# A change to a kernel

A Trainium2 kernel in Tile. Each change is traced through the code before it is run; then its result is given, and at the end why.

## The inputs

From the reference program:

~~~python
D_MODEL = 1024
BATCH = 1
SEQ = 512
DEPTH = 2
POOL_WINDOWS = (2, 4, 8, 16)
N_POOL_GROUPS = len(POOL_WINDOWS)
POOL_WIDTH = D_MODEL
POOL_GROUP = POOL_WIDTH // N_POOL_GROUPS
SSD_EXPAND = 2
SSD_INNER = SSD_EXPAND * D_MODEL
SSD_HEAD_DIM = 64
SSD_HEADS = SSD_INNER // SSD_HEAD_DIM
SSD_GROUPS = 4
SSD_HEADS_PER_GROUP = SSD_HEADS // SSD_GROUPS
SSD_STATE = 128
SSD_CONV = 5
SSD_CHUNK = 128
SSD_CONV_CH = SSD_INNER + 2 * SSD_GROUPS * SSD_STATE
N_BRANCHES = 2
D_FF = 2816
FFN_CONV = 3
ALPHA = (2 * DEPTH) ** 0.25
BETA = (8 * DEPTH) ** -0.25
LN_EPS = 1e-5
RMS_EPS = 1e-5
IN_SPLITS = (POOL_WIDTH, POOL_WIDTH + SSD_INNER, POOL_WIDTH + SSD_INNER + SSD_CONV_CH,
             POOL_WIDTH + SSD_INNER + SSD_CONV_CH + 2 * SSD_HEADS)
IN_COLS = IN_SPLITS[-1] + N_BRANCHES * D_MODEL
kernel_name = 'hybrid_pool_ssd_convffn_encoder'
_drawn_inputs = setup_inputs
def setup_inputs(seed: int = 0) -> dict:
    key = jax.random.key(seed)
    ks = jax.random.split(key, 21)
    nrm = lambda k, shp, sc: jax.random.normal(k, shp, jnp.float32) * sc
    L = DEPTH
    dt0 = jnp.exp(jax.random.uniform(ks[8], (L, 2, SSD_HEADS), jnp.float32,
                                     np.log(1e-3), np.log(1e-1)))
    return {
        'x': nrm(ks[0], (BATCH, SEQ, D_MODEL), 1.0),
        'w_in': nrm(ks[1], (L, D_MODEL, IN_COLS), D_MODEL ** -0.5),
        'pool_w': nrm(ks[2], (L, N_POOL_GROUPS, POOL_GROUP, POOL_GROUP), POOL_GROUP ** -0.5),
        'pool_scale': 1.0 + nrm(ks[3], (L, POOL_WIDTH), 0.02),
        'ssd_conv_w': nrm(ks[4], (L, SSD_CONV, SSD_CONV_CH), SSD_CONV ** -0.5),
        'ssd_conv_b': nrm(ks[5], (L, SSD_CONV_CH), 0.02),
        'a_log': jnp.log(jax.random.uniform(ks[6], (L, 2, SSD_HEADS), jnp.float32, 1.0, 16.0)),
        'dt_bias': dt0 + jnp.log(-jnp.expm1(-dt0)),
        'd_skip': 1.0 + nrm(ks[7], (L, SSD_HEADS), 0.02),
        'ssd_norm_g': 1.0 + nrm(ks[9], (L, SSD_INNER), 0.02),
        'w_ssd_proj': nrm(ks[10], (L, SSD_INNER, D_MODEL), SSD_INNER ** -0.5),
        'w_out': nrm(ks[11], (L, D_MODEL, D_MODEL), BETA * D_MODEL ** -0.5),
        'ln1_g': 1.0 + nrm(ks[12], (L, D_MODEL), 0.02),
        'ln1_b': nrm(ks[13], (L, D_MODEL), 0.02),
        'w_up': nrm(ks[14], (L, D_MODEL, 2 * D_FF), D_MODEL ** -0.5),
        'ffn_conv_w': nrm(ks[15], (L, FFN_CONV, 2 * D_FF), FFN_CONV ** -0.5),
        'ffn_conv_b': nrm(ks[16], (L, 2 * D_FF), 0.02),
        'w_down': nrm(ks[17], (L, D_FF, D_MODEL), BETA * D_FF ** -0.5),
        'ln2_g': 1.0 + nrm(ks[18], (L, D_MODEL), 0.02),
        'ln2_b': nrm(ks[19], (L, D_MODEL), 0.02),
    }
def setup_inputs(seed=0):
    import zlib
    import numpy as np
    out = dict(_drawn_inputs(seed))
    spreads = {}
    factors = {'pool_scale': 8.0,
     'ssd_conv_b': 6.519,
     'd_skip': 8.0,
     'ssd_norm_g': 8.0,
     'ffn_conv_b': 6.077}
    for name, (base, spread) in spreads.items():
        noise = np.random.default_rng([zlib.crc32(name.encode()), seed]).standard_normal(out[name].shape)
        drawn = base * np.exp(spread * noise) if base else spread * noise
        out[name] = __import__('jax').numpy.asarray(drawn.astype(out[name].dtype))
    for name, factor in factors.items():
        out[name] = (out[name] * factor).astype(out[name].dtype)
    return out
~~~

## The kernel

This version passes the check below. Parts that the changes do not touch are left out, as marked.

~~~python
from contextlib import ExitStack, nullcontext
from functools import partial
import concourse.bass as bass
import concourse.tile as tile
from concourse import mybir
from concourse.masks import make_identity
from concourse._compat import with_exitstack
F32 = mybir.dt.float32
F32R = mybir.dt.float32r
I32 = mybir.dt.int32
AF = mybir.ActivationFunctionType
ALU = mybir.AluOpType
PSUM = bass.MemoryType.PSUM
DRAM = bass.MemoryType.DRAM
P = 128
T = 512
D = 1024
KD = D // P
NCH = T // P
NL = 2
DFF = 2816
KF = DFF // P
ALPHA = (2 * NL) ** 0.25
EPS = 1e-5
WINDOWS = (2, 4, 8, 16)
OFF_Z = 1024
OFF_X = 3072
OFF_B = 5120
OFF_C = 5632
OFF_DT = 6144
OFF_G0 = 6208
OFF_G1 = 7232
NEG = -1.0e30
class WeightStream:
    def __init__(self, nc, tc, pool, plan, ahead, raw_bufs, bufs):
        self.nc, self.tc, self.pool = nc, tc, pool
        self.plan = plan
        self.subs = [(i, j) for i, r in enumerate(plan) for j in r["order"]]
        self.ahead = ahead
        self.raw_bufs, self.bufs = raw_bufs, bufs
        self.raw = {}
        self.done = {}
        self.next_raw = 0
        self.next_sub = 0
        self.pos = 0
        self.seq = []
        self.extra = {}
    def set_order(self, seq):
        self.seq = seq
    def _load(self, i):
        r = self.plan[i]
        raw = self.pool.tile([P, 2048], F32, tag="wraw", name=f"wraw{i}", bufs=self.raw_bufs)
        off = 0
        for src in r["srcs"]:
            _, a, b = src.shape
            self.nc.sync.dma_start(
                raw[:, off : off + a * b].rearrange("p (a b) -> p a b", a=a), src
            )
            off += a * b
        self.raw[i] = raw
    def load(self, n):
        while self.next_raw < n:
            self._load(self.next_raw)
            self.next_raw += 1
    def _split(self, s):
        i, view = self.seq[s]
        self.load(i + 1)
        src = view(self.raw[i])
        _, a, b = src.shape
        if s in self.extra:
            pool, bufs = self.extra[s]
        else:
            pool, bufs = self.pool, self.bufs
        h = pool.tile([P, 1024], F32R, tag="wh", name=f"wh{s}", bufs=bufs)
        l = pool.tile([P, 1024], F32R, tag="wl", name=f"wl{s}", bufs=bufs)
# ... lines 76 to 80 left out
    def fill(self, n):
        with self.tc.high_priority():
            while self.next_sub < min(n, len(self.seq)):
                self._split(self.next_sub)
                self.next_sub += 1
    def get(self, ahead=None):
        self.fill(self.pos + 1 + (self.ahead if ahead is None else ahead))
        r = self.done.pop(self.pos)
        self.pos += 1
        return r
class Job:
    def __init__(self, gen, ready):
        self.gen, self.ready, self.done = gen, ready, False
class Background:
    def __init__(self):
        self.jobs = []
        self.now = 0
    def spawn(self, gen, delay=0):
        job = Job(gen, self.now + delay)
        self.jobs.append(job)
        return job
    def tick(self):
        self.now += 1
        for job in list(self.jobs):
            if job.ready > self.now:
                continue
            try:
                wait = next(job.gen)
            except StopIteration:
                job.done = True
                self.jobs.remove(job)
                continue
            if wait:
                job.ready = self.now + wait
                return
    def finish(self, job):
        while not job.done:
            self.tick()
def weight_plan(l, w_in, pool_w, w_ssd_proj, w_out, w_up, w_down):
    raws, seq = [], []
    def rows(w, k0, k1, c0, c1):
        return w[l, k0 * P : k1 * P, c0:c1].rearrange("(k p) c -> p k c", p=P)
    def add(srcs, views):
        i = len(raws)
        raws.append({"srcs": srcs, "order": range(len(views))})
        return [(i, v) for v in views]
    def shaped(off, a, b):
        return lambda r: r[:, off : off + a * b].rearrange("p (a b) -> p a b", a=a)
    def cols(off, a, b, b0, b1):
        return lambda r: r[:, off : off + a * b].rearrange("p (a b) -> p a b", a=a)[:, :, b0:b1]
    def pair(w, c0):
        return add([rows(w, 0, KD, c0, c0 + 256)],
                   [cols(0, KD, 256, 0, 128), cols(0, KD, 256, 128, 256)])
    def ktiles(w, k0, k1, c0, n):
        return add([rows(w, k0, k1, c0, c0 + n)],
                   [shaped((k - k0) * n, 1024 // n, n) for k in range(k0, k1, 1024 // n)])
    def ssdp(g):
        r = []
        for half in range(2):
            c0 = half * 512
            r += add([rows(w_ssd_proj, 4 * g, 4 * g + 4, c0, c0 + 512)],
                     [cols(0, 4, 512, 0, 256), cols(0, 4, 512, 256, 512)])
        return r
    def bc(g):
        return add([rows(w_in, 0, KD, OFF_B + g * P, OFF_B + (g + 1) * P),
                    rows(w_in, 0, KD, OFF_C + g * P, OFF_C + (g + 1) * P)],
                   [shaped(0, KD, P), shaped(KD * P, KD, P)])
    def unit(u):
        return pair(w_in, OFF_X + 256 * u) + ktiles(w_in, 0, KD, OFF_Z + 256 * u, 256)
    def pooled(g):
        r = pair(w_in, 256 * g)
        r += pair(w_in, OFF_G0 + 256 * g)
        r += add([pool_w[l, g].rearrange("(k p) c -> p k c", p=P)], [shaped(0, 2, 256)])
        return r
    def gated(g):
        return pair(w_in, OFF_G1 + 256 * g)
    def tokens(w, kn):
        r = []
        for half in range(2):
            for k in range(0, kn, 4):
                r += ktiles(w, k, min(k + 4, kn), half * 512, 512)
        return r
    seq += add([rows(w_in, 0, KD, OFF_DT, OFF_DT + 64)], [shaped(0, KD, 64)])
    for g in range(4):
        seq += bc(g) + unit(2 * g) + unit(2 * g + 1)
        if g == 1:
            seq += pooled(0)
        if g > 0:
            seq += ssdp(g - 1)
    seq += pooled(1) + gated(0) + ssdp(3) + gated(1)
    for g in (2, 3):
        seq += pooled(g) + gated(g)
    seq += tokens(w_out, KD)
    for j in range(0, KF, 2):
        a = pair(w_up, j * P)
        b = pair(w_up, DFF + j * P)
        seq += [a[0], b[0], a[1], b[1]]
    seq += tokens(w_down, KF)
    return raws, seq
@with_exitstack
def tile_hybrid_pool_ssd_convffn_encoder(
    ctx: ExitStack,
    tc: tile.TileContext,
    x: bass.AP,
    w_in: bass.AP,
    pool_w: bass.AP,
    pool_scale: bass.AP,
# ... lines 188 to 204 left out
):
# ... lines 206 to 208 left out
    base = ctx.enter_context(tc.tile_pool(name="base", bufs=1))
    psa = ctx.enter_context(tc.tile_pool(name="psa", bufs=4, space=PSUM))
    psb = ctx.enter_context(tc.tile_pool(name="psb", bufs=4, space=PSUM))
    dram = ctx.enter_context(tc.tile_pool(name="dram", bufs=1, space=DRAM))
    def bank_a(name):
        return psa.tile([P, 512], F32, tag="a", name=name)
    def bank_b(name):
        return psb.tile([P, 512], F32, tag="b", name=name)
    ident = base.tile([P, P], F32, name="ident")
    make_identity(nc, ident)
    ones = base.tile([P, P], F32, name="ones")
    nc.gpsimd.memset(ones, 1.0)
    def triangle(name, pattern_step, channel, base_value):
        t = base.tile([P, P], F32, name=name)
        nc.gpsimd.affine_select(
            out=t, in_=ones, pattern=[[pattern_step, P]], compare_op=ALU.is_ge, fill=0.0,
            base=base_value, channel_multiplier=channel,
        )
        return t
    tri_f = triangle("tri_f", 1, -1, 0)
    tri_b = triangle("tri_b", -1, 1, 0)
    after = triangle("after", -1, 1, -1)
    before = triangle("before", 1, -1, -1)
    ctx.enter_context(tc.manual_schedule(engines={mybir.EngineType.PE}))
    raws, seq = [], []
# ... lines 234 to 237 left out
    wpool = ctx.enter_context(tc.tile_pool(name="wpool", bufs=1))
    ws = WeightStream(nc, tc, wpool, raws, 2, 2, 3)
    ws.set_order(seq)
    xts = {}
    def new_xt(tag):
        xts["h"] = base.tile([P, KD, T], F32R, tag="xth", name=f"xth{tag}")
        xts["l"] = base.tile([P, KD, T], F32R, tag="xtl", name=f"xtl{tag}")
    def mm3(ps, ah, al, bh, bl, first, last):
        nc.tensor.matmul(ps, lhsT=ah, rhs=bh, start=first, stop=False)
        nc.tensor.matmul(ps, lhsT=ah, rhs=bl, start=False, stop=False)
        nc.tensor.matmul(ps, lhsT=al, rhs=bh, start=False, stop=last)
    def transpose_x(c, k0, xc, tag):
        ps = bank_b(f"xtp{tag}_{c}_{k0}")
# ... lines 251 to 262 left out
    def queue_transposes(c, xc, tag):
        for k0 in (0, 4):
            xq.append(partial(transpose_x, c, k0, xc, tag))
    def param_rows(name, srcs):
        t = small.tile([P, P], F32, tag=name, name=f"{name}c")
        o = 0
        for s in srcs:
            nc.gpsimd.dma_start(t[o : o + s.shape[0], :], s)
            o += s.shape[0]
        return t, o
    def columns(tn):
        t, n = tn
        ps = bank_b("colp")
        nc.tensor.transpose(ps[:, :n], t[:n, :], ident[:n, :n])
        nc.vector.tensor_copy(t[:, :n], ps[:, :n])
    small = ctx.enter_context(tc.tile_pool(name="small", bufs=1))
    acd = [dram.tile([64, T], F32, name=f"acd{l}") for l in range(NL)]
    xsp = dram.tile([T, D], F32, name="xsp")
    bg = Background()
    xq = []
    def feature_tiles(name, n):
        tiles = []
        for i in range(n):
            wh, wl = ws.get()
            ps = bank_a(f"{name}{i}")
            for k in range(KD):
                mm3(ps[: wh.shape[2], :], wh[:, k, :], wl[:, k, :], xts["h"][:, k, :],
                    xts["l"][:, k, :], k == 0, k == KD - 1)
                if k % 2:
                    bg.tick()
            tiles.append(ps)
        return tiles
    def first_tiles(name, n, fresh=False):
        tiles = [bank_a(f"{name}{i}") for i in range(n)]
        def transpose_to(left):
            while len(xq) > left:
                done = xq.pop(0)()
            return done
        got = [ws.get(0)] if fresh else []
# ... lines 302 to 305 left out
        for t0, before in (
            (0, {(0, n - 1): 4, (1, n - 2): 2, (1, n - 1): 1}), (256, {(0, n - 1): 0})
        ):
# ... lines 309 to 319 left out
    def conv(dst, ps, taps, bias):
        mid = len(taps) // 2
        nc.scalar.activation(dst, ps, AF.Identity, bias=bias, scale=taps[mid])
        for j, tap in enumerate(taps):
            s = j - mid
            if s == 0:
                continue
            o0, o1 = max(0, -s), T - max(0, s)
            nc.vector.scalar_tensor_tensor(
                dst[:, o0:o1], ps[:, o0 + s : o1 + s], tap, dst[:, o0:o1],
                op0=ALU.mult, op1=ALU.add,
            )
    def rsqrt(pool, v, name):
        n = v.shape[1]
        i = pool.tile([P, n], I32, tag="rsi", name=f"rsi{name}", bufs=2)
        t = pool.tile([P, n], F32, tag="rst", name=f"rst{name}", bufs=2)
        nc.vector.tensor_scalar(i, v.bitcast(I32), 1, None, op0=ALU.arith_shift_right)
        nc.vector.tensor_scalar(i, i, -1.0, float(0x5F3759DF), op0=ALU.mult, op1=ALU.add)
        y = i.bitcast(F32)
        for _ in range(3):
            nc.vector.tensor_tensor(t, y, y, op=ALU.mult)
            nc.vector.scalar_tensor_tensor(t, t, -0.5, v, op0=ALU.mult, op1=ALU.mult)
            nc.vector.scalar_tensor_tensor(y, t, 1.5, y, op0=ALU.add, op1=ALU.mult)
        return y
    def token_projection(l, name, src_h, src_l, kn, xcs, lnp, gt, bt, finish, final=False):
        sts = []
        for c in range(NCH):
            n = 4 if final and c == NCH - 1 else 2
            sts.append(lnp.tile([P, n, 6], F32, tag=f"st{c}", name=f"st{name}{c}"))
        eps = lnp.tile([P, 1], F32, tag="eps", name=f"eps{name}")
        nc.vector.memset(eps, EPS)
        warm = lnp.tile([P, 1], F32, tag="warm", name=f"warm{name}")
        def root(c, mv):
            v = mv[:, 1:2]
            r = lnp.tile([P, 3], F32, tag="root", name=f"root{name}{c}", bufs=2)
            y, t = r[:, 0:1], r[:, 1:2]
            nc.scalar.activation(t, v, AF.Sqrt, bias=eps)
            nc.vector.reciprocal(y, t)
            nc.vector.tensor_scalar(v, v, EPS, y, op0=ALU.add, op1=ALU.mult)
            nc.vector.tensor_scalar(t, v, y, -0.5, op0=ALU.mult, op1=ALU.mult)
            nc.vector.scalar_tensor_tensor(y, t, 1.5, y, op0=ALU.add, op1=ALU.mult)
            return y
        def pieces(half, c):
            if final and half == 1 and c == NCH - 1:
                return [slice(0, 256), slice(256, 512)]
            return [slice(0, 512)]
        def project(half, c, k, wh, wl, cols=None):
            s = slice(c * P, (c + 1) * P)
            for p in cols or pieces(half, c):
                ps = banks[c] if p.start == 0 else extra_bank
                mm3(ps[:, p], src_h[k][:, s], src_l[k][:, s], wh[:, p], wl[:, p],
                    k == 0, k == kn - 1)
        def residual(c, half, cols, ps):
            c0, c1 = half * 512 + cols.start, half * 512 + cols.stop
            xs = xcs[c][:, c0:c1]
            nc.vector.scalar_tensor_tensor(
                xs, xs, ALPHA, ps[:, cols], op0=ALU.mult, op1=ALU.add
            )
            n = D // sts[c].shape[1]
            for o in range(c0, c1, n):
                nc.vector.bn_stats(sts[c][:, o // n, :], xcs[c][:, o : o + n])
# ... lines 381 to 384 left out
        for half in range(2):
# ... lines 386 to 398 left out
            for c in range(NCH):
# ... lines 400 to 414 left out
                with tc.high_priority():
                    xc = xcs[c]
                    mv = lnp.tile([P, 2], F32, tag="mv", name=f"mv{name}{c}", bufs=2)
# ... lines 418 to 438 left out
    xip = xin_ctx.enter_context(tc.tile_pool(name="xip", bufs=1, side="right"))
    with tc.high_priority():
        for c in range(NCH):
            xc = xip.tile([P, D], F32, tag=f"x{c}", name=f"xi{c}")
# ... lines 443 to 446 left out
    edge = base.tile([P, 4, 2, 8], F32, name="edge")
    for gi, w in enumerate(WINDOWS):
        half = w // 2
        for t in range(half):
            nc.gpsimd.memset(edge[:, gi, 0, t : t + 1], 1.0 / (t + half))
            nc.gpsimd.memset(edge[:, gi, 1, t : t + 1], 1.0 / (w - t))
    for l in range(NL):
        fw = ffn_conv_w[l].rearrange("j (t p) -> (j t) p", p=P)
# ... lines 455 to 462 left out
        pcw, pcb, pf0, pf1 = [t for t, _ in prows]
        dtb = small.tile([P, 64], F32, tag="dtb", name=f"dtb{l}")
        nc.gpsimd.dma_start(dtb, dt_bias[l].rearrange("d h -> (d h)").partition_broadcast(P))
        nea = small.tile([P, 64], F32, tag="nea", name=f"nea{l}")
        nc.gpsimd.dma_start(nea, a_log[l].rearrange("d h -> (d h)").partition_broadcast(P))
        dsk = small.tile([P, 32], F32, tag="dsk", name=f"dsk{l}")
        nc.gpsimd.dma_start(dsk, d_skip[l].partition_broadcast(P))
        def xbc_taps(ft):
            return [pcw[:, j * 24 + ft : j * 24 + ft + 1] for j in range(5)]
        def xbc_bias(ft):
            return pcb[:, ft : ft + 1]
        mix = ExitStack()
        accp = mix.enter_context(tc.tile_pool(name=f"accp{l}", bufs=1))
        acc = accp.tile([P, KD, T], F32, name=f"acc{l}")
        dt_ctx = ExitStack()
        ssd_ctx = ExitStack()
        sp = ssd_ctx.enter_context(tc.tile_pool(name=f"sp{l}", bufs=1))
        def conv_silu(ps, ft, name, tag="cv", bufs=2):
            cv = sp.tile([P, T], F32, tag=tag, name=name, bufs=bufs)
            conv(cv, ps, xbc_taps(ft), xbc_bias(ft))
            nc.scalar.activation(cv, cv, AF.Silu)
            return cv
        def transpose_tokens(src, name):
            ps = bank_b(name)
            for c in range(NCH):
                nc.tensor.transpose(
                    ps[:, c * P : (c + 1) * P], src[:, c * P : (c + 1) * P], ident
                )
            return ps.rearrange("p (c n) -> p c n", c=NCH)
        grp = {}
        def make_bc(g, tiles):
            bt = conv_silu(tiles[0], 16 + g, f"bt{l}_{g}")
            ct = sp.tile([P, T], F32, tag="ct", name=f"ct{l}_{g}", bufs=2)
            conv(ct, tiles[1], xbc_taps(20 + g), xbc_bias(20 + g))
            nc.scalar.activation(ct, ct, AF.Silu)
            return bg.spawn(bc_job(g, bt, ct), 10)
        def bc_job(g, bt, ct):
            btok = sp.tile([P, NCH, P], F32, tag="btok", name=f"btok{l}_{g}", bufs=2)
            nc.scalar.copy(btok, transpose_tokens(bt, f"btp{l}_{g}"))
            yield 1
            ps = bank_b(f"scp{l}_{g}")
            for c in range(NCH):
                s = slice(c * P, (c + 1) * P)
                nc.tensor.matmul(ps[:, s], lhsT=bt[:, s], rhs=ct[:, s], start=True, stop=True)
            sct = sp.tile([P, T], F32, tag="sct", name=f"sct{l}_{g}", bufs=2)
            nc.scalar.copy(sct, ps)
            yield 1
            grp[g] = (ct, btok, sct)
        dts = {}
        def dt_job(ps):
            raw = dtp.tile([64, T], F32, tag="dtraw", name=f"dtraw{l}")
# ... lines 514 to 521 left out
            def t(name, keep=False):
                if keep:
                    return small.tile(shp, F32, tag=name, name=f"{name}{l}")
                return dtp.tile(shp, F32, tag=name, name=f"{name}{l}")
            v = t("dtv")
            nc.vector.tensor_tensor(
                v, pt[:, :256].rearrange("p (c h) -> p c h", c=NCH),
                dtb[:, None, :].broadcast_to(shp), op=ALU.add,
            )
            e = t("dte")
            nc.vector.scalar_tensor_tensor(e, v, -1.0, v, op0=ALU.mult, op1=ALU.min)
            nc.scalar.activation(e, e, AF.Exp)
            den = t("dtd")
            nc.vector.tensor_scalar(den, e, 2.0, None, op0=ALU.add)
            nc.vector.reciprocal(den, den)
            s = t("dts")
# ... lines 538 to 542 left out
            for n in (13, 11, 9, 7, 5, 3):
                nc.vector.scalar_tensor_tensor(
                    p, p, 1.0 / n, q, op0=ALU.add, op1=ALU.mult
                )
            nc.vector.scalar_tensor_tensor(p, p, 1.0, s, op0=ALU.add, op1=ALU.mult)
# ... lines 548 to 562 left out
            rows = dtp.tile([64, T], F32, tag="acr", name=f"acr{l}")
# ... lines 564 to 571 left out
            pcv = pc[:, :256].rearrange("p (c h) -> p c h", c=NCH)
            ef = t("ef", True)
            nc.scalar.activation(ef, pcv, AF.Exp)
            lnd = t("lnd")
            nc.vector.tensor_scalar(lnd, dt, 1.0e-37, None, op0=ALU.max)
            nc.scalar.activation(lnd, lnd, AF.Ln)
            nac = t("nac", True)
            nc.vector.tensor_tensor(nac, lnd, pcv, op=ALU.subtract)
            yield 3
            pw = bank_b(f"wstp{l}")
            for d, tri in ((0, after), (1, before)):
                nc.tensor.matmul(
                    pw[:, d * 128 : (d + 1) * 128].rearrange("p (c h) -> p c h", c=NCH),
                    lhsT=tri, rhs=adt[:, :, d * 32 : (d + 1) * 32], start=True, stop=True,
                )
            wst = t("wst", True)
            nc.scalar.activation(
                wst.rearrange("p c (d h) -> p d c h", d=2),
# ... lines 590 to 594 left out
            nc.tensor.matmul(
                po[:, :256], lhsT=ones, rhs=adt.rearrange("p c h -> p (c h)"),
                start=True, stop=True,
            )
            pov = po[:, :256].rearrange("p (c h) -> p c h", c=NCH)
            tot = small.tile([P, 2, 2, 32], F32, tag="tot", name=f"tot{l}")
# ... lines 601 to 606 left out
        zst = {}
        def x_job(u, i, cv, xtok):
            nc.scalar.copy(
                xtok[:, :, i * P : (i + 1) * P], transpose_tokens(cv, f"xt{l}_{u}_{i}")
            )
            yield 1
        def unit(u):
            nm = f"{l}_{u}"
            xtok = sp.tile([P, NCH, 256], F32, tag="xtok", name=f"xtok{nm}", bufs=2)
            xjobs = []
            for i in range(2):
                (xps,) = feature_tiles(f"xp{nm}_{i}_", 1)
                cv = conv_silu(xps, 2 * u + i, f"xc{nm}_{i}")
                xjobs.append(bg.spawn(x_job(u, i, cv, xtok), 11))
            zs = sp.tile([P, NCH, 256], F32, tag="zs", name=f"zs{nm}", bufs=3)
            wz = [ws.get() for _ in range(2)]
            for cc in range(2):
                ps = bank_a(f"zp{nm}_{cc}")
                for ci in range(2):
                    c = 2 * cc + ci
                    s = slice(c * P, (c + 1) * P)
                    for k in range(KD):
                        wh, wl = wz[k // 4]
                        mm3(ps[:, ci * 256 : (ci + 1) * 256], xts["h"][:, k, s], xts["l"][:, k, s],
                            wh[:, k % 4, :], wl[:, k % 4, :], k == 0, k == KD - 1)
                        if k % 4 == 3:
                            bg.tick()
                nc.scalar.activation(
                    zs[:, 2 * cc : 2 * cc + 2, :],
                    ps.rearrange("p (c n) -> p c n", c=2), AF.Silu,
                )
            return bg.spawn(unit_job(u, xtok, zs, xjobs), 1)
        ytiles = {}
        heads_done = [0]
        def heads_job():
            while not dts:
                yield 0
            nac = dts["nac"]
            ms = {}
            def decay(h):
                m = sp.tile([P, 2, T], F32, tag="m", name=f"m{l}_{h}", bufs=3)
                nc.scalar.dma_start(
                    m, acd[l].rearrange("(d h) t -> d h t", d=2)[:, h, :].partition_broadcast(P)
                )
                for d in range(2):
                    mv = m[:, d].rearrange("p (c t) -> p c t", c=NCH)
                    nc.gpsimd.affine_select(
                        out=mv, in_=mv, pattern=[[0, NCH], [1 - 2 * d, P]],
                        compare_op=ALU.is_ge, fill=NEG, base=0, channel_multiplier=2 * d - 1,
                    )
                    for c in range(NCH):
                        mc = m[:, d, c * P : (c + 1) * P]
                        col = d * 32 + h
                        nc.scalar.activation(mc, mc, AF.Exp, bias=nac[:, c, col : col + 1])
                nc.vector.tensor_tensor(m[:, 0], m[:, 0], m[:, 1], op=ALU.add)
                ms[h] = (m, bg.now)
            for h in range(3):
                decay(h)
            for h in range(32):
                u, hh = h // 4, h % 4
                m, start = ms.pop(h)
                while u // 2 not in grp or u not in ytiles or bg.now < start + (6 if h else 7):
                    yield 0
                nc.vector.tensor_tensor(m[:, 0], m[:, 0], grp[u // 2][2], op=ALU.mult)
                yield 2
                xtok, y = ytiles[u]
                ps = bank_b(f"ydp{l}_{h}")
                for c in range(NCH):
                    for q in range(2):
                        t0 = c * P + q * 64
                        nc.tensor.matmul(
                            ps[q * 64 : (q + 1) * 64, c * 64 : (c + 1) * 64],
                            lhsT=m[:, 0, t0 : t0 + 64],
                            rhs=xtok[:, c, hh * 64 : (hh + 1) * 64], start=True, stop=True,
                        )
                yv = y[:, :, hh * 64 : (hh + 1) * 64]
                nc.vector.tensor_tensor(
                    yv, yv, ps[:, :256].rearrange("p (c q) -> p c q", c=NCH), op=ALU.add
                )
                heads_done[0] = h + 1
                if h + 3 < 32:
                    decay(h + 3)
                yield 1
        def unit_job(u, xtok, zs, xjobs):
            nm = f"{l}_{u}"
            g = u // 2
            while not (dts and g in grp and all(j.done for j in xjobs)):
                yield 0
            ct, btok, sct = grp[g]
            ef, nac, wst, tot = dts["ef"], dts["nac"], dts["wst"], dts["tot"]
            def hb(tile_, c0, c1, d, h0=4 * u, nh=4):
                return tile_[:, c0:c1, d * 32 + h0 : d * 32 + h0 + nh][:, :, :, None].broadcast_to(
                    [P, c1 - c0, nh, 64]
                )
            def h4(ap):
                return ap.rearrange("p c (h q) -> p c h q", q=64)
            xw = sp.tile([P, 2, 3, 256], F32, tag="xw", name=f"xw{nm}")
            for d in range(2):
                nc.gpsimd.tensor_tensor(
                    h4(xw[:, d]), h4(xtok[:, d : d + 3, :]), hb(wst, d, d + 3, d), op=ALU.mult
                )
            while u and u - 1 not in zst:
                yield 0
            y = sp.tile([P, NCH, 256], F32, tag="y", name=f"y{nm}")
            nc.gpsimd.tensor_tensor(
                h4(y), h4(xtok),
                dsk[:, None, 4 * u : 4 * u + 4][:, :, :, None].broadcast_to([P, NCH, 4, 64]),
                op=ALU.mult,
            )
            ytiles[u] = (xtok, y)
            yield 4
            st = {}
            for i in range(1, 4):
                ps = bank_b(f"stp{nm}_{i}")
                for d, c in ((0, i - 1), (1, 4 - i)):
                    nc.tensor.matmul(
                        ps[:, d * 256 : (d + 1) * 256], lhsT=btok[:, c, :],
                        rhs=xw[:, d, c - d, :], start=True, stop=True,
                    )
                s_new = sp.tile([P, 512], F32, tag="st", name=f"s{nm}_{i}", bufs=3)
                if i == 1:
                    nc.scalar.copy(s_new, ps)
                else:
                    nc.gpsimd.tensor_tensor(
                        s_new.rearrange("p (d h q) -> p d h q", d=2, q=64),
# ... lines 732 to 735 left out
                    )
                    nc.vector.tensor_tensor(s_new, s_new, ps, op=ALU.add)
                st[i] = s_new
                yield 1
            yield 4
            for c in (1, 2, 0, 3):
                ps = bank_b(f"yop{nm}_{c}")
                yo = sp.tile([P, 2, 256], F32, tag="yo", name=f"yo{nm}_{c}", bufs=2)
                for d in range(2):
                    i = c if d == 0 else 3 - c
                    if i == 0:
                        continue
                    nc.tensor.matmul(
                        ps[:, d * 256 : (d + 1) * 256], lhsT=ct[:, c * P : (c + 1) * P],
                        rhs=st[i][:, d * 256 : (d + 1) * 256], start=True, stop=True,
                    )
                d0, d1 = (1 if c == 0 else 0), (1 if c == 3 else 2)
                efv = ef[:, c, :].rearrange("p (d h) -> p d h", d=2)
                nc.vector.tensor_tensor(
# ... lines 755 to 757 left out
                        [P, d1 - d0, 4, 64]),
                    op=ALU.mult,
                )
                for d in range(d0, d1):
                    nc.gpsimd.tensor_tensor(y[:, c, :], y[:, c, :], yo[:, d, :], op=ALU.add)
                yield 1
            while heads_done[0] < 4 * u + 4:
                yield 0
            nc.vector.tensor_tensor(zs, zs, y, op=ALU.mult)
            zst[u] = zs
            if u % 2:
                yield from norm(g, *new_yt(g))
        def norm(g, yth, ytl):
            ss = sp.tile([P, NCH, 2], F32, tag="ss", name=f"ss{l}_{g}", bufs=2)
            for i in range(2):
                for c in range(NCH):
                    sq = sp.tile([P, 256], F32, tag="yo", name=f"sq{l}_{g}_{i}_{c}", bufs=2)
# ... lines 775 to 777 left out
            rs = sp.tile([P, NCH], F32, tag="rs", name=f"rs{l}_{g}", bufs=2)
            nc.vector.tensor_tensor(rs, ss[:, :, 0], ss[:, :, 1], op=ALU.add)
            nc.vector.tensor_scalar(rs, rs, 1.0 / 512.0, EPS, op0=ALU.mult, op1=ALU.add)
            rs = rsqrt(sp, rs, f"{l}_{g}")
            for i in range(2):
                zs = zst[2 * g + i]
                for c in range(NCH):
                    nc.vector.tensor_scalar(
                        zs[:, c, :], zs[:, c, :], rs[:, c : c + 1], None, op0=ALU.mult
                    )
            yield 12
            for i in range(2):
                zs = zst[2 * g + i]
                for j in range(2):
                    f = 2 * i + j
                    ps = bank_b(f"ytp{l}_{g}_{f}")
                    for c in range(NCH):
                        nc.tensor.transpose(
                            ps[:, c * P : (c + 1) * P], zs[:, c, j * P : (j + 1) * P], ident
                        )
                    gc = 24 + 4 * g + f
# ... lines 799 to 804 left out
        def ssd_project(g, yth, ytl):
            for j2 in range(4):
                wh, wl = ws.get()
                for ji in range(2):
                    j = 2 * j2 + ji
                    ps = bank_a(f"spp{l}_{g}_{j}")
                    for k in range(4):
                        s = slice(ji * P, (ji + 1) * P)
                        mm3(ps, wh[:, k, s], wl[:, k, s], yth[:, k, :], ytl[:, k, :],
                            k == 0, k == 3)
                        if k % 2:
                            bg.tick()
                    if g == 0:
                        nc.scalar.copy(acc[:, j, :], ps)
                    else:
                        nc.vector.tensor_tensor(acc[:, j, :], acc[:, j, :], ps, op=ALU.add)
        yts = {}
        def new_yt(g):
            pool = accp
            yts[g] = (
                pool.tile([P, 4, T], F32R, tag="yth", name=f"yth{l}_{g}"),
                pool.tile([P, 4, T], F32R, tag="ytl", name=f"ytl{l}_{g}"),
            )
            return yts[g]
        def pooling(g):
            w = WINDOWS[g]
            half = w // 2
            ups = feature_tiles(f"up{l}_{g}_", 2)
            ph, pl = [], []
            for i in range(2):
                nm = f"{l}_{g}_{i}"
                u = pp.tile([P, T + 16], F32, tag="u", name=f"u{nm}", bufs=1)
                nc.vector.memset(u[:, 0:8], 0.0)
                nc.vector.memset(u[:, T + 8 : T + 16], 0.0)
                nc.scalar.copy(u[:, 8 : T + 8], ups[i])
                s = pp.tile([P, T + 16], F32, tag="us", name=f"us{nm}", bufs=1)
                src, n, span = u, T + 16, 1
                while span < w:
                    n -= span
                    nc.vector.tensor_tensor(s[:, :n], src[:, :n], src[:, span : span + n], op=ALU.add)
                    src, span = s, span * 2
                win = s[:, 8 - half : 8 - half + T]
                pd = pp.tile([P, T], F32, tag="pd", name=f"pd{nm}", bufs=1)
                uc = u[:, 8 : T + 8]
                nc.vector.scalar_tensor_tensor(
                    pd, win, 1.0 / w, uc, op0=ALU.mult, op1=ALU.subtract
                )
                for e, t0 in ((0, 0), (1, T - half)):
                    nc.vector.tensor_tensor(
                        pd[:, t0 : t0 + half], win[:, t0 : t0 + half], edge[:, g, e, :half],
                        op=ALU.mult,
                    )
                    nc.vector.tensor_tensor(
                        pd[:, t0 : t0 + half], pd[:, t0 : t0 + half], uc[:, t0 : t0 + half],
                        op=ALU.subtract,
                    )
                h = pp.tile([P, T], F32R, tag="ph", name=f"ph{nm}", bufs=2)
                lo = pp.tile([P, T], F32R, tag="pl", name=f"pl{nm}", bufs=2)
                nc.scalar.copy(h, pd)
                nc.vector.tensor_tensor(lo, pd, h, op=ALU.subtract)
                ph.append(h)
                pl.append(lo)
            gp = []
            for j in range(2):
                (gps,) = feature_tiles(f"g0p{l}_{g}_{j}", 1)
                t = pp.tile([P, T], F32, tag="gp", name=f"gp{l}_{g}_{j}", bufs=4)
                nc.scalar.activation(t, gps, AF.Sigmoid)
                gp.append(t)
            wh, wl = ws.get()
            pps = []
            for j in range(2):
                ps = bank_a(f"pop{l}_{g}_{j}")
                for k in range(2):
                    s = slice(j * P, (j + 1) * P)
                    mm3(ps, wh[:, k, s], wl[:, k, s], ph[k], pl[k], k == 0, k == 1)
                bg.tick()
                pps.append(ps)
            for j in range(2):
                pc = 40 + 2 * g + j
# ... lines 884 to 887 left out
        def gate1(g):
            g1 = []
            for j in range(2):
                (gps,) = feature_tiles(f"g1p{l}_{g}_{j}", 1)
                t = pp.tile([P, T], F32, tag="g1", name=f"g1{l}_{g}_{j}", bufs=2)
                nc.scalar.activation(t, gps, AF.Sigmoid)
                g1.append(t)
            return g1
        ujobs = []
        for g in range(4):
            if g == 0:
# ... lines 899 to 901 left out
                if l == 0:
                    xin_ctx.close()
                else:
                    xctx.close()
                dtp = dt_ctx.enter_context(
                    tc.tile_pool(name=f"dtp{l}", bufs=1, side="right"))
                dt_ready = bg.spawn(dt_job(t3[0]))
                bg.spawn(heads_job())
                bg.tick()
                make_bc(0, t3[1:])
            else:
                make_bc(g, feature_tiles(f"bc{l}_{g}_", 2))
            ujobs.append(unit(2 * g))
            ujobs.append(unit(2 * g + 1))
            if g == 0:
                bg.finish(dt_ready)
                pp_ctx = ExitStack()
                pp = pp_ctx.enter_context(tc.tile_pool(name=f"pp{l}", bufs=1, side="right"))
            if g == 1:
                p0 = pooling(0)
            if g > 0:
                bg.finish(ujobs[2 * g - 1])
                ssd_project(g - 1, *yts[g - 1])
        mh, ml = [], []
        def merge(g, gp, g1):
            for i in range(2):
                j = 2 * g + i
                nc.gpsimd.tensor_tensor(g1[i], g1[i], acc[:, j, :], op=ALU.mult)
                nc.vector.tensor_tensor(g1[i], g1[i], gp[i], op=ALU.add)
                h = mp.tile([P, T], F32R, tag=f"mh{j}", name=f"mh{l}_{j}")
                lo = mp.tile([P, T], F32R, tag=f"ml{j}", name=f"ml{l}_{j}")
                nc.scalar.copy(h, g1[i])
                nc.vector.tensor_tensor(lo, g1[i], h, op=ALU.subtract)
                mh.append(h)
                ml.append(lo)
        p1 = pooling(1)
        g10 = gate1(0)
        bg.finish(ujobs[7])
        ssd_ctx.close()
        mp = mix.enter_context(tc.tile_pool(name=f"mp{l}", bufs=1))
# ... lines 942 to 949 left out
        xp = xctx.enter_context(tc.tile_pool(name=f"xp{l}", bufs=1, side="right"))
        xcs = []
        xsrc = x_in if l == 0 else xsp
        for c in range(NCH):
            xc = xp.tile([P, D], F32, tag=f"x{c}", name=f"x{l}_{c}")
            nc.gpsimd.dma_start(xc, xsrc[c * P : (c + 1) * P, :])
            xcs.append(xc)
        def bcast(pool, name, src):
            t = pool.tile([P, D], F32, tag=name, name=f"{name}{l}")
            nc.gpsimd.dma_start(t, src.partition_broadcast(P))
            return t
        g1t, b1t = bcast(mp, "lng", ln1_g[l]), bcast(mp, "lnb", ln1_b[l])
# ... lines 962 to 968 left out
        fp = ffn.enter_context(tc.tile_pool(name=f"fp{l}", bufs=1))
        ft_ctx = ExitStack()
        ft = ft_ctx.enter_context(tc.tile_pool(name=f"ft{l}", bufs=2))
        ah, al = [], []
        def ffn_taps(i):
            r = [pf0[:, i : i + 1], pf0[:, 44 + i : 45 + i], pf1[:, i : i + 1]]
            return r, pf1[:, 44 + i : 45 + i]
        first = first_tiles(f"fu{l}_", 3)
        for j in range(KF):
# ... lines 978 to 985 left out
            cg = ft.tile([P, T], F32, tag="cg", name=f"cg{l}_{j}")
            cv = ft.tile([P, T], F32, tag="cvv", name=f"cvv{l}_{j}")
# ... lines 988 to 991 left out
            h = fp.tile([P, T], F32R, tag=f"ah{j}", name=f"ah{l}_{j}")
            lo = fp.tile([P, T], F32R, tag=f"al{j}", name=f"al{l}_{j}")
# ... lines 994 to 998 left out
        lnp = ffn.enter_context(tc.tile_pool(name=f"lnp{l}", bufs=1))
# ... lines 1000 to 1002 left out
        def finish(c, xc):
            rows = slice(c * P, (c + 1) * P)
            if l == NL - 1:
                nc.sync.dma_start(y_out[rows, :512], xc[:, :512])
                q = nc.scalar if c == NCH - 1 else nc.sync
                q.dma_start(y_out[rows, 512:], xc[:, 512:])
            else:
                nc.sync.dma_start(xsp[rows, :], xc)
                queue_transposes(c, xc, f"f{l}")
# ... lines 1012 to 1014 left out
_INS = ['x', 'w_in', 'pool_w', 'pool_scale', 'ssd_conv_w', 'ssd_conv_b', 'a_log', 'dt_bias',
        'd_skip', 'ssd_norm_g', 'w_ssd_proj', 'w_out', 'ln1_g', 'ln1_b', 'w_up', 'ffn_conv_w',
        'ffn_conv_b', 'w_down', 'ln2_g', 'ln2_b']
_OUTS = [((1, 512, 1024), 'float32')]
def kernel(**inputs):
# ... lines 1020 to 1026 left out
    for name in _INS:
        a = _np.ascontiguousarray(inputs[name])
        arrays[f"in_{name}_dram"] = a
        args.append(nc.dram_tensor(f"in_{name}_dram", a.shape, _mybir.dt.from_np(a.dtype), kind="ExternalInput").ap())
    for i, (shape, dtype) in enumerate(_OUTS):
        dt = _mybir.dt.from_np(_np.dtype(dtype))
        args.append(nc.dram_tensor(f"out_{i}_dram", shape, dt, kind="ExternalOutput").ap())
# ... lines 1034 to 1036 left out
    got = tuple(r.results[0][f"out_{i}_dram"] for i in range(len(_OUTS)))
    return got[0]
~~~

## The check

Each version is built for the chip and then run in the instruction-level simulator with its race detector on. The run must end, and the outputs must be finite and agree with the reference within bounds. A version can fail by a data race, a semaphore race, a deadlock, NaN or inf, wrong values, a read of memory that it has not written, or a refusal by the build. The simulator fills memory that was never written with NaN and refuses most reads of bytes that still belong to an earlier tile. Tile gives a tile its slot at its first write; tiles of one tag take their slots in the order in which the code first writes them, while other ready work may be reordered; a deadlock over slots is found when the kernel is built.

## Change 1, to the kernel above

~~~diff
--- before.py
+++ after.py
@@ -145,8 +145,10 @@
         return add([rows(w_in, 0, KD, OFF_B + g * P, OFF_B + (g + 1) * P),
                     rows(w_in, 0, KD, OFF_C + g * P, OFF_C + (g + 1) * P)],
                    [shaped(0, KD, P), shaped(KD * P, KD, P)])
-    def unit(u):
-        return pair(w_in, OFF_X + 256 * u) + ktiles(w_in, 0, KD, OFF_Z + 256 * u, 256)
+    def xgroup(g):
+        return pair(w_in, OFF_X + 512 * g) + pair(w_in, OFF_X + 512 * g + 256)
+    def zgroup(g):
+        return [s for k in (0, 4) for s in ktiles(w_in, k, k + 4, OFF_Z + 512 * g, 512)]
     def pooled(g):
         r = pair(w_in, 256 * g)
         r += pair(w_in, OFF_G0 + 256 * g)
@@ -162,7 +164,7 @@
         return r
     seq += add([rows(w_in, 0, KD, OFF_DT, OFF_DT + 64)], [shaped(0, KD, 64)])
     for g in range(4):
-        seq += bc(g) + unit(2 * g) + unit(2 * g + 1)
+        seq += bc(g) + xgroup(g) + zgroup(g)
         if g == 1:
             seq += pooled(0)
         if g > 0:
@@ -610,7 +612,8 @@
                 xtok[:, :, i * P : (i + 1) * P], transpose_tokens(cv, f"xt{l}_{u}_{i}")
             )
             yield 1
-        def unit(u):
+        zs_of = {}
+        def x_unit(u):
             nm = f"{l}_{u}"
             xtok = sp.tile([P, NCH, 256], F32, tag="xtok", name=f"xtok{nm}", bufs=2)
             xjobs = []
@@ -618,24 +621,31 @@
                 (xps,) = feature_tiles(f"xp{nm}_{i}_", 1)
                 cv = conv_silu(xps, 2 * u + i, f"xc{nm}_{i}")
                 xjobs.append(bg.spawn(x_job(u, i, cv, xtok), 11))
-            zs = sp.tile([P, NCH, 256], F32, tag="zs", name=f"zs{nm}", bufs=3)
-            wz = [ws.get() for _ in range(2)]
-            for cc in range(2):
-                ps = bank_a(f"zp{nm}_{cc}")
-                for ci in range(2):
-                    c = 2 * cc + ci
-                    s = slice(c * P, (c + 1) * P)
-                    for k in range(KD):
-                        wh, wl = wz[k // 4]
-                        mm3(ps[:, ci * 256 : (ci + 1) * 256], xts["h"][:, k, s], xts["l"][:, k, s],
-                            wh[:, k % 4, :], wl[:, k % 4, :], k == 0, k == KD - 1)
-                        if k % 4 == 3:
+            return bg.spawn(unit_job(u, xtok, xjobs), 1)
+        def z_group(g):
+            zg = sp.tile([P, NCH, 512], F32, tag="zs", name=f"zs{l}_{g}", bufs=2)
+            banks = [bank_a(f"zp{l}_{g}_{c}") for c in range(NCH)]
+            def product(c, k, wh, wl, kk):
+                s = slice(c * P, (c + 1) * P)
+                mm3(banks[c], xts["h"][:, k, s], xts["l"][:, k, s],
+                    wh[:, kk, :], wl[:, kk, :], k == 0, k == KD - 1)
+            for b in range(2):
+                wh, wl = ws.get()
+                for kk in range(2):
+                    for c in range(NCH):
+                        product(c, 2 * b + kk, wh, wl, kk)
+                        if c % 2:
                             bg.tick()
-                nc.scalar.activation(
-                    zs[:, 2 * cc : 2 * cc + 2, :],
-                    ps.rearrange("p (c n) -> p c n", c=2), AF.Silu,
-                )
-            return bg.spawn(unit_job(u, xtok, zs, xjobs), 1)
+            got = [ws.get(1) for _ in range(2)]
+            for c in range(NCH):
+                for b in range(2):
+                    wh, wl = got[b]
+                    for kk in range(2):
+                        product(c, 4 + 2 * b + kk, wh, wl, kk)
+                    bg.tick()
+                nc.scalar.activation(zg[:, c, :], banks[c], AF.Silu)
+            for i in range(2):
+                zs_of[2 * g + i] = zg[:, :, i * 256 : (i + 1) * 256]
         ytiles = {}
         heads_done = [0]
         def heads_job():
@@ -644,21 +654,20 @@
             nac = dts["nac"]
             ms = {}
             def decay(h):
-                m = sp.tile([P, 2, T], F32, tag="m", name=f"m{l}_{h}", bufs=3)
-                nc.scalar.dma_start(
-                    m, acd[l].rearrange("(d h) t -> d h t", d=2)[:, h, :].partition_broadcast(P)
-                )
-                for d in range(2):
-                    mv = m[:, d].rearrange("p (c t) -> p c t", c=NCH)
+                m = sp.tile([P, T], F32, tag="m", name=f"m{l}_{h}", bufs=3)
+                mb = sp.tile([P, T], F32, tag="mb", name=f"mb{l}_{h}", bufs=2)
+                for d, t in enumerate((m, mb)):
+                    col = d * 32 + h
+                    nc.scalar.dma_start(t, acd[l][col : col + 1, :].partition_broadcast(P))
+                    mv = t.rearrange("p (c t) -> p c t", c=NCH)
                     nc.gpsimd.affine_select(
                         out=mv, in_=mv, pattern=[[0, NCH], [1 - 2 * d, P]],
                         compare_op=ALU.is_ge, fill=NEG, base=0, channel_multiplier=2 * d - 1,
                     )
                     for c in range(NCH):
-                        mc = m[:, d, c * P : (c + 1) * P]
-                        col = d * 32 + h
+                        mc = t[:, c * P : (c + 1) * P]
                         nc.scalar.activation(mc, mc, AF.Exp, bias=nac[:, c, col : col + 1])
-                nc.vector.tensor_tensor(m[:, 0], m[:, 0], m[:, 1], op=ALU.add)
+                nc.vector.tensor_tensor(m, m, mb, op=ALU.add)
                 ms[h] = (m, bg.now)
             for h in range(3):
                 decay(h)
@@ -667,7 +676,7 @@
                 m, start = ms.pop(h)
                 while u // 2 not in grp or u not in ytiles or bg.now < start + (6 if h else 7):
                     yield 0
-                nc.vector.tensor_tensor(m[:, 0], m[:, 0], grp[u // 2][2], op=ALU.mult)
+                nc.vector.tensor_tensor(m, m, grp[u // 2][2], op=ALU.mult)
                 yield 2
                 xtok, y = ytiles[u]
                 ps = bank_b(f"ydp{l}_{h}")
@@ -676,7 +685,7 @@
                         t0 = c * P + q * 64
                         nc.tensor.matmul(
                             ps[q * 64 : (q + 1) * 64, c * 64 : (c + 1) * 64],
-                            lhsT=m[:, 0, t0 : t0 + 64],
+                            lhsT=m[:, t0 : t0 + 64],
                             rhs=xtok[:, c, hh * 64 : (hh + 1) * 64], start=True, stop=True,
                         )
                 yv = y[:, :, hh * 64 : (hh + 1) * 64]
@@ -687,7 +696,7 @@
                 if h + 3 < 32:
                     decay(h + 3)
                 yield 1
-        def unit_job(u, xtok, zs, xjobs):
+        def unit_job(u, xtok, xjobs):
             nm = f"{l}_{u}"
             g = u // 2
             while not (dts and g in grp and all(j.done for j in xjobs)):
@@ -761,8 +770,9 @@
                 for d in range(d0, d1):
                     nc.gpsimd.tensor_tensor(y[:, c, :], y[:, c, :], yo[:, d, :], op=ALU.add)
                 yield 1
-            while heads_done[0] < 4 * u + 4:
+            while heads_done[0] < 4 * u + 4 or u not in zs_of:
                 yield 0
+            zs = zs_of[u]
             nc.vector.tensor_tensor(zs, zs, y, op=ALU.mult)
             zst[u] = zs
             if u % 2:
@@ -843,19 +853,20 @@
                     n -= span
                     nc.vector.tensor_tensor(s[:, :n], src[:, :n], src[:, span : span + n], op=ALU.add)
                     src, span = s, span * 2
-                win = s[:, 8 - half : 8 - half + T]
-                pd = pp.tile([P, T], F32, tag="pd", name=f"pd{nm}", bufs=1)
+                win = pd = s[:, 8 - half : 8 - half + T]
+                ends = pp.tile([P, 2, 8], F32, tag="ends", name=f"ends{nm}", bufs=1)
                 uc = u[:, 8 : T + 8]
+                for e, t0 in ((0, 0), (1, T - half)):
+                    nc.vector.tensor_tensor(
+                        ends[:, e, :half], win[:, t0 : t0 + half], edge[:, g, e, :half],
+                        op=ALU.mult,
+                    )
                 nc.vector.scalar_tensor_tensor(
                     pd, win, 1.0 / w, uc, op0=ALU.mult, op1=ALU.subtract
                 )
                 for e, t0 in ((0, 0), (1, T - half)):
                     nc.vector.tensor_tensor(
-                        pd[:, t0 : t0 + half], win[:, t0 : t0 + half], edge[:, g, e, :half],
-                        op=ALU.mult,
-                    )
-                    nc.vector.tensor_tensor(
-                        pd[:, t0 : t0 + half], pd[:, t0 : t0 + half], uc[:, t0 : t0 + half],
+                        pd[:, t0 : t0 + half], ends[:, e, :half], uc[:, t0 : t0 + half],
                         op=ALU.subtract,
                     )
                 h = pp.tile([P, T], F32R, tag="ph", name=f"ph{nm}", bufs=2)
@@ -911,8 +922,9 @@
                 make_bc(0, t3[1:])
             else:
                 make_bc(g, feature_tiles(f"bc{l}_{g}_", 2))
-            ujobs.append(unit(2 * g))
-            ujobs.append(unit(2 * g + 1))
+            ujobs.append(x_unit(2 * g))
+            ujobs.append(x_unit(2 * g + 1))
+            z_group(g)
             if g == 0:
                 bg.finish(dt_ready)
                 pp_ctx = ExitStack()
~~~

### Trace

1. Hunks in order.
 - `weight_plan`: `unit` becomes `xgroup` (two pairs) and `zgroup` (two raw tiles of [P,4,512], four views [P,2,512]).
 - `seq`: per group `bc`, `xgroup`, `zgroup`.
 - `unit` splits into `x_unit` (tags `xtok`, `cv`) and `z_group` (tag `zs` now [P,4,512] bufs=2; four PSUM tiles of tag `a`).
 - `decay`: `m` shrinks to [P,T] bufs=3, new tag `mb` [P,T] bufs=2, two DMAs.
 - `heads_job` indexes `m` in two dimensions.
 - `unit_job` takes `zs` from `zs_of` and waits for it.
 - `pooling`: tag `pd` goes, its result is written over `s`; new tag `ends`.
 - Call sites: two `x_unit`, then `z_group`.

2. Weight order. `xgroup(g)` gives columns OFF_X+512g in four 128-wide views, which `x_unit(2g)` and `x_unit(2g+1)` take with one `get` each. `zgroup` yields k pairs 0-1, 2-3, 4-5, 6-7. `z_group` uses `2*b+kk` for the first two gets and `4+2*b+kk` for the last two, so each weight meets its own k. `zs_of[2g+i]` takes columns 256i, which are the columns unit 2g+i had before.

3. Do the `wh`/`wl` slots (bufs=3) suffice where two weights are held at once? Let the first z sub be p. `get()` fills p..p+2; the second fills p+3, reusing p's slot after p's eight products. The first `get(1)` at p+2 fills only to p+3. The second, at p+3, fills p+4, which takes p+1's slot, and p+1's products are already issued. Live: p+2, p+3, p+4. Three slots hold them.

4. PSUM shape and accumulation. Each `product` writes 512 fp32 columns, exactly one 2 KiB bank. `start` is true only at k=0 and the four open groups sit in four separate banks, so no group clears another's written bits. The Trainium skill's PSUM page confines a start flag's clearing to the bank and the quadrants written. Values are sound here.

5. The four banks at once. `bank_a` has `bufs=4`, and z0..z3 all stay live until their Silu at the end. Their first writes come in the order c=0,1,2,3 at k=0. The previous four tiles of tag `a` are the x tiles, called x0..x3. So by the k=0 product of z3, all of x0..x3 must have been released, x3 included. What releases x3? `conv` in `conv_silu`, which reads `ps` and writes `cv`.

6. Slots of tag `cv`: `def conv_silu(ps, ft, name, tag="cv", bufs=2)`. In a group, the first writes are `bt` (#1), x0 (#2), x1 (#3), x2 (#4), x3 (#5). Number 5 can get a slot only once #3 is released. The readers of #3 include the transposes of its `x_job`, through `transpose_tokens(cv, ...)`, on TensorE. When are those emitted?

7. Ticks, with now = t when `make_bc` returns. `feature_tiles` ticks at k=1,3,5,7, four per tile.
 - x0 ends at t+4; its job is spawned with delay 11, ready t+15.
 - x1 ends at t+8; ready t+19.
 - x2 ends at t+12; ready t+23.
 - x3 ends at t+16; ready t+27.
 - `bc_job` is ready at t+10 and its second step is t+11 at the earliest, which frees #1.
 In `z_group`, b=0, kk=0: z0 and z1 products, tick to t+17; z2 and z3 products, tick to t+18. The z3 k=0 product therefore precedes tick t+18 in the code. The transposes of x1 cannot come before tick t+19. Other jobs ahead in the list can delay them further, never advance them, because `if job.ready > self.now: continue`.

8. Can TensorE take those transposes first? `ctx.enter_context(tc.manual_schedule(engines={mybir.EngineType.PE}))` places TensorE under manual order, and the tick-and-delay machinery makes sense only if its code order is kept. The TensorE page of the Trainium skill says matmuls start and complete in program order, with only weight loads pulled ahead; a transpose is a matmul there. The cycle is then: z3's first matmul waits for x3's bank; x3's bank waits for its conv; the conv waits for the slot of `cv` #3; that slot waits for x1's transposes; they sit behind z3's first matmul. No other engine can break it.

9. Did the older order have the same cycle? There z of unit 2g ran between x1 and x2, with eight ticks: x2 ended at t+20 and x3 at t+24. Its z tiles needed only one bank at a time. x1's transposes, ready at t+19, preceded everything that waits for x3's bank. The rearrangement removed those eight ticks and added the four-bank demand, while `cv` stayed at 2. The first group of layer 0 already meets it: extra jobs there only push the x jobs later, and `bg.finish(dt_ready)` comes after `z_group`.

10. `decay`. `m` and `mb` are each written by a DMA over the full tile before `affine_select`, the Exp and the add, so no unwritten byte is read. `acd[l][col:col+1,:]` with col = d*32+h picks the row that the old view picked. The slice keeps a unit dimension, so the broadcast source may be [P,1,512] against [P,512]; counts match, and whether the builder objects to the unit dimension is not shown. `mb` has only the add as its last reader, so its two slots recycle.

11. `unit_job`'s new wait. Unit 2g+1's job needs `zs_of`, filled at the end of `z_group` at trace time, and the `bg.finish` calls come later. Tag `zs` holds two groups; for g=2 its slot waits for the norm of group 0, whose job `bg.finish(ujobs[1])` has driven through before. That closes.

12. `pooling`. `ends` copies the scaled edge windows out of `win` before the in-place `scalar_tensor_tensor`, which writes exactly the elements it reads as in0. The edge columns are then overwritten from `ends` minus `uc`. For w=16, half=8 fits `ends[..., 8]`. Same result as before.

13. Space. `zs` goes from 12 to 16 KiB per partition, `m`+`mb` from 12 to 10, and `pd` gives back 2 KiB. Growth in `sp` is 2 KiB; the total cannot be formed from the printed lines.

14. Weighing. Arithmetic, weight slots and pooling hold. The slot cycle of steps 5 to 8 is met in the first group on every schedule that keeps TensorE's code order, and the builder finds slot deadlocks. The unit dimension in step 10 and the space growth are lesser possibilities of a refusal. The forecast is a deadlock over the `cv` slots and the `a` banks.

Verdict before the run: it deadlocks (chance of passing: 9 in 100).

### Result

The version deadlocked.

~~~text
DeadlockException: Deadlock detected!
Tile pcwc_8009 (needed by I-8010, InstDMACopy from kernel.py::272) is waiting for a slot of tag 'pcw' of pool 'small' (bufs=1); all of that tag's slots are held by pcwc_141.
Tile pcbc_8011 (needed by I-8012, InstDMACopy from kernel.py::272) is waiting for a slot of tag 'pcb' of pool 'small' (bufs=1); all of that tag's slots are held by pcbc_143.
Tile pf0c_8015 (needed by I-8016, InstDMACopy from kernel.py::272) is waiting for a slot of tag 'pf0' of pool 'small' (bufs=1); all of that tag's slots are held by pf0c_147.
Tile pf1c_8017 (needed by I-8018, InstDMACopy from kernel.py::272) is waiting for a slot of tag 'pf1' of pool 'small' (bufs=1); all of that tag's slots are held by pf1c_149.
Tile dsk1_8024 (needed by I-8025, InstDMACopy from kernel.py::471) is waiting for a slot of tag 'dsk' of pool 'small' (bufs=1); all of that tag's slots are held by dsk0_156.
Tile wraw7_890 (needed by I-891, InstDMACopy from kernel.py::56) is waiting for a slot of tag 'wraw' of pool 'wpool' (bufs=2); all of that tag's slots are held by wraw5_630, wraw6_794.
Tile wh10_690 (needed by I-692, InstTensorCopy from kernel.py::78) is waiting for a slot of tag 'wh' of pool 'wpool' (bufs=3); all of that tag's slots are held by wh7_533, wh8_583, wh9_632.
Tile xc0_1_1_618 (needed by I-619, InstActivation from kernel.py::324) is waiting for a slot of tag 'cv' of pool 'sp0' (bufs=2); all of that tag's slots are held by xc0_0_1_523, xc0_1_0_576.
Tile zp0_0_3_629 (needed by I-657, InstMatmult from kernel.py::248) is waiting for a slot of tag 'a' of pool 'psa' (bufs=4); all of that tag's slots are held by xp0_1_1_0_587, zp0_0_0_626, zp0_0_1_627, zp0_0_2_628.
Tile mb0_2_771 (needed by I-780, InstDMACopy from kernel.py::661) is waiting for a slot of tag 'mb' of pool 'sp0' (bufs=2); all of that tag's slots are held by mb0_0_733, mb0_1_752.
[cut]
~~~

## Trying a fix

Steps 5 to 8 found it: `zp0_0_3` waits on `xp0_1_1_0`, and `xc0_1_1` waits in `cv` on `xc0_0_1`. The transposes of unit 2g must precede `z_group`; finishing its x jobs there guarantees that, whereas a third `cv` slot leaves it to tick timing.

~~~diff
--- before.py
+++ after.py
@@ -614,4 +614,5 @@
             yield 1
         zs_of = {}
+        xjobs_of = {}
         def x_unit(u):
             nm = f"{l}_{u}"
@@ -622,6 +623,9 @@
                 cv = conv_silu(xps, 2 * u + i, f"xc{nm}_{i}")
                 xjobs.append(bg.spawn(x_job(u, i, cv, xtok), 11))
+            xjobs_of[u] = xjobs
             return bg.spawn(unit_job(u, xtok, xjobs), 1)
         def z_group(g):
+            for job in xjobs_of[2 * g]:
+                bg.finish(job)
             zg = sp.tile([P, NCH, 512], F32, tag="zs", name=f"zs{l}_{g}", bufs=2)
             banks = [bank_a(f"zp{l}_{g}_{c}") for c in range(NCH)]
~~~

The transposes that read x0 and x1 now stand before every z matmul, so both `cv` slots free, the convs of x2 and x3 run, and the four `a` banks follow. The x jobs wait for no z result, so the finish loop ends, and no bytes are added. What remains is the 2 KiB growth of `sp`, unprinted lines, and the `b` banks, where x transposes of a later group may wait for `xtok` ahead of head matmuls. Chance of passing: 75 in 100.

The patched version passed the check.

The pass confirms the cause and that these lines suffice; the patched version was not run on a chip. The patch cures the fault for the check and keeps the whole change. It orders a little more than the cycle needs: the transposes of x0 and x1 now precede even z0's first product, though x1's need only precede z3's. Calling `z_group` between the two `x_unit` calls, with the weight order changed to match, would not be enough alone: z3's first product would stand before tick t+10, while its bank waits for x1's conv, and that conv waits for the slot of `bt`, which `bc_job` frees at t+11 at the earliest.

## Why change 1 failed

A PSUM slot whose tile is read is free only once its reader has run, and a reader that makes the first write of a new tile must first have a slot to write. TensorE keeps code order here (`tc.manual_schedule`; the Trainium skill's TensorE page has matmuls in program order), so whatever frees the written slot must stand before the product that needs the bank. Earlier, z ran between x1 and x2, and its eight ticks gave the delayed transposes that place.

On a chip. The build stops while the instructions are being ordered, so no program exists and nothing reaches a chip.

The trace in hindsight. Steps 5 to 8 decided it and hold: bank order, the fifth `cv` tile, the earliest tick of the transposes and the place of z3's first product all recount correctly. Step 3 relied on the partly left-out `_split`. Step 11 rests on the partly left-out `norm`. The doubts of steps 10 and 13, the unit dimension of `acd[l][col : col + 1, :]` and the growth in space, are settled by the patched version, which keeps both and passes.

To carry over. When loops are regrouped so that more PSUM banks are open at once, follow each bank's release through the slot its reader must write, and compare the tick at which the background job frees that slot with the TensorE instruction that needs the bank.
